# A change to a kernel

A Trainium2 kernel in Tile. Each change is traced through the code before it is run; then its result is given, and at the end why.

## The inputs

From the reference program:

~~~python
D_MODEL = 1024
BATCH = 1
SEQ = 512
DEPTH = 1
D_PLE = 256
EPS = 1e-6
GLA_HEADS = 4
GLA_DK = 64
GLA_DV = 128
GLA_LOWRANK = 16
GLA_TAU = 16.0
GLA_CHUNK = 64
GLA_QK = GLA_HEADS * GLA_DK
GLA_V = GLA_HEADS * GLA_DV
CONV_WIDTH = D_MODEL // 2
CONV_K = 3
D_MIX = GLA_V + CONV_WIDTH
IN_SPLIT_SIZES = (GLA_QK, GLA_QK, GLA_V, GLA_V, GLA_LOWRANK, CONV_WIDTH, CONV_WIDTH, CONV_WIDTH)
D_IN = sum(IN_SPLIT_SIZES)
IN_SPLIT_POINTS = tuple(int(c) for c in np.cumsum(IN_SPLIT_SIZES)[:-1])
N_GROUPS = 4
EXPERTS_PER_GROUP = 4
N_EXPERTS = N_GROUPS * EXPERTS_PER_GROUP
TOP_K = 2
D_EXPERT = D_MODEL // 2
kernel_name = "hymba_gla_shortconv_hiermoe_ple"
_drawn_inputs = setup_inputs
def setup_inputs(seed: int = 0) -> dict:
    key = jax.random.key(seed)
    ks = jax.random.split(key, 24)
    f32 = jnp.float32
    def nrm(k, shape, scale):
        return jax.random.normal(k, shape, f32) * scale
    def gain(k, shape):
        return 1.0 + 0.02 * jax.random.normal(k, shape, f32)
    L = DEPTH
    return {
        "x": nrm(ks[0], (BATCH, SEQ, D_MODEL), 1.0),
        "p": nrm(ks[1], (DEPTH, BATCH, SEQ, D_PLE), 1.0),
        "g_mix": gain(ks[2], (L, D_MODEL)),
        "w_in": nrm(ks[3], (L, D_MODEL, D_IN), D_MODEL ** -0.5),
        "w_gla_gate": nrm(ks[4], (L, GLA_LOWRANK, GLA_QK), GLA_LOWRANK ** -0.5),
        "b_gla_gate": nrm(ks[5], (L, GLA_QK), 0.1),
        "g_gla_out": gain(ks[6], (L, GLA_DV)),
        "w_conv": nrm(ks[7], (L, CONV_K, CONV_WIDTH), CONV_K ** -0.5),
        "w_out": nrm(ks[8], (L, D_MIX, D_MODEL), D_MIX ** -0.5),
        "g_moe": gain(ks[9], (L, D_MODEL)),
        "w_group": nrm(ks[10], (L, D_MODEL, N_GROUPS), D_MODEL ** -0.5),
        "b_group": nrm(ks[11], (L, N_GROUPS), 0.01),
        "w_router": nrm(ks[12], (L, D_MODEL, N_EXPERTS), D_MODEL ** -0.5),
        "b_router": nrm(ks[13], (L, N_EXPERTS), 0.01),
        "w_exp_gate": nrm(ks[14], (L, N_EXPERTS, D_MODEL, D_EXPERT), D_MODEL ** -0.5),
        "w_exp_up": nrm(ks[15], (L, N_EXPERTS, D_MODEL, D_EXPERT), D_MODEL ** -0.5),
        "w_exp_down": nrm(ks[16], (L, N_EXPERTS, D_EXPERT, D_MODEL), D_EXPERT ** -0.5),
        "g_ple": gain(ks[17], (L, D_MODEL)),
        "w_ple_gate": nrm(ks[18], (L, D_MODEL, D_MODEL), D_MODEL ** -0.5),
        "w_ple_proj": nrm(ks[19], (L, D_PLE, D_MODEL), D_PLE ** -0.5),
        "g_final": gain(ks[20], (D_MODEL,)),
    }
def setup_inputs(seed=0):
    import zlib
    import numpy as np
    out = dict(_drawn_inputs(seed))
    spreads = {}
    factors = {'b_gla_gate': 2.73,
     'g_gla_out': 5.081,
     'g_moe': 3.58,
     'b_group': 4.377,
     'b_router': 8.0,
     'g_ple': 8.0,
     'g_final': 2.952}
    for name, (base, spread) in spreads.items():
        noise = np.random.default_rng([zlib.crc32(name.encode()), seed]).standard_normal(out[name].shape)
        drawn = base * np.exp(spread * noise) if base else spread * noise
        out[name] = __import__('jax').numpy.asarray(drawn.astype(out[name].dtype))
    for name, factor in factors.items():
        out[name] = (out[name] * factor).astype(out[name].dtype)
    return out
~~~

## The kernel

This version passes the check below. Parts that the changes do not touch are left out, as marked.

~~~python
from contextlib import ExitStack
import concourse.bass as bass
import concourse.tile as tile
from concourse import mybir
from concourse.masks import make_identity
from concourse._compat import with_exitstack
F32 = mybir.dt.float32
F32R = mybir.dt.float32r
BF16 = mybir.dt.bfloat16
I32 = mybir.dt.int32
U8 = mybir.dt.uint8
AF = mybir.ActivationFunctionType
OP = mybir.AluOpType
AX = mybir.AxisListType
PSUM = bass.MemoryType.PSUM
P = 128
S = 512
D = 1024
NT = S // P
NK = D // P
NP = 2
DK = 64
DV = 128
RANK = 16
TAU = 16.0
NE = 16
NG = 4
EPG = 4
DE = 512
DPLE = 256
EPS = 1e-6
OUT_OF_RANGE = 4096.0
CAP = 88
CH = 2112
HALF = 512
REST = (0,) * 8 + (2,) * 4 + (6,) * 4
CAPS = (6,) * 12 + (5,) * 4
def merged(main, side):
    done = 0
    for i, step in enumerate(main):
        step()
        while done < (i + 1) * len(side) // len(main):
            side[done]()
            done += 1
class Stream:
    def __init__(self, nc, pool, cap):
        self.nc, self.hl, self.cap, self.rest, self.held = nc, pool, cap, 0, []
        self.free, self.specs, self.loaded, self.ready, self.live = [], [], [], [], 0
    def add_slots(self, pool, n):
        self.free += [(pool, f"raw{i}") for i in range(n)]
        self.load()
    def add(self, src, r0, nk, c0, cn, c1=None, c1n=0, gain=None):
        self.specs.append((src, r0, nk, c0, cn, c1, c1n, gain))
    def slot(self, cols, dt=F32):
        at = self.free.pop(0)
        return at, at[0].tile([P, cols], dt, tag=at[1], name=at[1])
    def give(self, at):
        if len(self.held) < self.rest:
            self.held.append(at)
        else:
            while len(self.held) > self.rest:
                self.free.append(self.held.pop(0))
            self.free.append(at)
        self.load()
    def load(self, n=99, parts=1, eng=None):
        eng = eng or self.nc.sync
        while n and self.free and self.specs:
            n -= 1
            spec = self.specs.pop(0)
            if callable(spec):
                spec()
                continue
            src, r0, nk, c0, cn, c1, c1n, gain = spec
            w = cn + c1n
            at, raw = self.slot(nk * w)
            v = raw.rearrange("p (k c) -> p k c", k=nk)
            rows = src[r0:r0 + nk * P, :].rearrange("(k p) c -> p k c", p=P)
            for i in range(parts):
                ks = slice(nk // parts * i, nk // parts * (i + 1))
                eng.dma_start(v[:, ks, :cn], rows[:, ks, c0:c0 + cn])
                if c1n:
                    eng.dma_start(v[:, ks, cn:], rows[:, ks, c1:c1 + c1n])
            self.loaded += [(raw, nk // 2, w, 0, None, gain), (raw, nk // 2, w, 1, at, gain)]
    def split(self, hi=None, lo=None, eng=None, later=False):
        eng = eng or self.nc.vector
        raw, n, w, i, at, gain = self.loaded.pop(0)
        if hi is None:
            hi = self.hl.tile([P, n * w], F32R, tag="hi", name="hi")
            lo = self.hl.tile([P, n * w], F32R, tag="lo", name="lo")
# ... lines 90 to 101 left out
        def rest():
            for lo_ in los:
                lo_()
            if at is not None:
                self.give(at)
# ... lines 107 to 110 left out
    def pump(self, n=1, eng=None):
        while n and self.loaded and self.live < self.cap:
            self.split(eng=eng)
            self.live += 1
            n -= 1
    def take(self):
        if not self.ready:
            assert self.live < self.cap
            self.pump()
        return self.ready.pop(0)
    def done(self, n=1):
        self.live -= n
@with_exitstack
def hymba_layer(ctx, tc, x, p, g_mix, w_in, w_gla_gate, b_gla_gate, g_gla_out, w_conv, w_out,
# ... lines 125 to 129 left out
    ve, se, pe, ge, sy = nc.vector, nc.scalar, nc.tensor, nc.gpsimd, nc.sync
    ctx.enter_context(tc.manual_schedule())
    def pool(stack, name, bufs, **kw):
        return stack.enter_context(tc.tile_pool(name=name, bufs=bufs, **kw))
# ... lines 134 to 140 left out
    h2d = dram.tile([S, D], F32, name="h2d")
    xd = dram.tile([S + P, D], F32, name="xd")
    def mm_ps(name):
        return ps.tile([P, HALF], F32, tag="mm", name=name)
    def aux_ps(name):
        return psa.tile([P, HALF], F32, tag="aux", name=name)
    def half(i):
        return slice(i * HALF, (i + 1) * HALF)
    def tok(t):
        return slice(t * P, (t + 1) * P)
    W = Stream(nc, hlp, 6)
    def add_columns(src, c0, c1=None, c1n=0, gain=None):
        for i in range(2):
            W.add(src, HALF * i, 4, c0, HALF, c1, c1n, gain if gain is None else gain[:, 4 * i:4 * i + 4])
    xt = [ring.tile([P, 2 * D], F32, tag=f"x{i}", name=f"xs{i}") for i in range(2)]
    def X(t):
        return xt[t // 2][:, (t % 2) * D:(t % 2 + 1) * D]
    ident = consts.tile([P, P], F32, name="ident")
    ones = consts.tile([P, P], F32, name="ones")
    neghalf = consts.tile([P, 1], F32, name="neghalf")
    epst = consts.tile([P, 1], F32, name="epst")
    gmoe = consts.tile([P, D], F32, name="gmoe")
    cst = consts.tile([P, 40], F32, name="cst")
    wr = consts.tile([P, NK, 20], F32, name="wr")
    brt = consts.tile([P, 20], F32, name="brt")
    lg = consts.tile([P, NT, 20], F32, name="lg")
    later = consts.tile([P, 5, 4, 4], U8, name="later")
    ohg = consts.tile([P, NT, NG], F32, name="ohg")
    Aa, Af = (consts.tile([P, NT, NG, EPG], BF16, name=f"A{i}") for i in range(2))
    key = consts.tile([P, NT, NE], F32, name="key")
    iota1 = consts.tile([P, CAP], BF16, name="iota1")
    vals = consts.tile([P, NT, NE, 5], BF16, name="vals")
    onesb = consts.tile([P, P], BF16, name="onesb")
    trib = consts.tile([P, P], BF16, name="trib")
    rtp = pool(ctx, "rtp", 2)
    def make_routing():
        small_i = dict(allow_small_or_imprecise_dtypes=True)
        ge.iota(iota1, pattern=[[1, CAP]], base=1, channel_multiplier=0, **small_i)
        ge.iota(vals[:, :, :, 0], pattern=[[0, NT], [0, NE]], base=0, channel_multiplier=1, **small_i)
        ge.iota(vals[:, :, :, 1], pattern=[[P, NT], [0, NE]], base=-int(OUT_OF_RANGE), channel_multiplier=0, **small_i)
        ge.memset(onesb, 1.0)
        ge.affine_select(trib, onesb, pattern=[[1, P]], compare_op=OP.is_gt, fill=0.0, base=0, channel_multiplier=-1)
        ge.memset(later, 0.0)
        for j in range(4):
            ge.memset(later[:, :, j, j:], 1.0)
    def norm_rows(v, junk, name):
        s2 = small.tile([P, 2], F32, tag="s2", name="s2" + name)
        se.activation(junk[0], v[:, :HALF], AF.Square, scale=D ** -0.5, accum_out=s2[:, 0:1])
        ve.scalar_tensor_tensor(junk[1], v[:, HALF:], 1.0 / D, v[:, HALF:], op0=OP.mult, op1=OP.mult,
                                accum_out=s2[:, 1:2])
        m = small.tile([P, 1], F32, tag="ms", name="ms" + name)
        ve.scalar_tensor_tensor(m, s2[:, 0:1], EPS, s2[:, 1:2], op0=OP.add, op1=OP.add)
        r = small.tile([P, 1], F32, tag="rstd", name="rs" + name)
        ge.tensor_tensor(r, m, neghalf, op=OP.pow)
        return r
    def bcast(dst, vec, n, eng=ge):
        eng.dma_start(dst, bass.AP(tensor=vec.tensor, offset=vec.offset, ap=[[0, P], [1, n]]))
# ... lines 198 to 204 left out
    def t2k(name, dt=F32):
        return t2.tile([P, HALF], dt, tag="t2", name=name)
    def txk(name, dt=F32):
        return tx.tile([P, HALF], dt, tag="tx", name=name)
    hTh = hp.tile([P, NK, S], F32R, name="hTh")
    hTl = hp.tile([P, NK, S], F32R, name="hTl")
# ... lines 211 to 216 left out
    def load_x(t):
        for i in range(2):
            sy.dma_start(X(t)[:, half(i)], x[tok(t), half(i)])
    load_x(0)
    rows = mc.tile([P, P], F32, name="rows")
    wg = mc.tile([RANK, 256], F32, name="wg")
    ve.memset(rows, 0.0)
    def load_row(eng, r0, vec):
        n = vec.shape[-1] // P
        eng.dma_start(rows[r0:r0 + n, :], vec[0].rearrange("(k p) -> k p", p=P))
# ... lines 227 to 243 left out
    def small_loads():
        ge.dma_start(wr[:, :, 0:4], w_group[0].rearrange("(k p) c -> p k c", p=P))
        ge.dma_start(wr[:, :, 4:20], w_router[0].rearrange("(k p) c -> p k c", p=P))
        bcast(brt[:, 0:4], b_group[0], 4)
        bcast(brt[:, 4:20], b_router[0], 16)
        bcast(gmoe, g_moe[0], D)
    bgla, ggla, wcv = cst[:, 8:10], cst[:, 10:11], cst[:, 11:23]
    def make_cst(a, b_):
        pt = aux_ps(f"pt_rows{a}")
        pe.transpose(pt[:, :b_], rows[:b_, :], ident[:b_, :b_])
        ve.tensor_copy(cst[:, a:b_], pt[:, a:b_])
    def warm(n, pw):
        for _ in range(n):
            pe.matmul(pw[:, :P], ones, ones, start=True, stop=True)
    pw = mm_ps("pw")
    def fold_gain():
        for k in range(NK):
            ge.tensor_scalar(wr[:, k, :], wr[:, k, :], cst[:, 23 + k:24 + k], None, op0=OP.mult)
    xn, rin = {}, {}
    def norm_in(t):
        xn[t] = junk = [txk(f"xn{t}_{i}") for i in range(2)]
        rin[t] = norm_rows(X(t)[:, :], junk, f"mix{t}")
    def scale_in(t):
        junk, r = xn[t], rin[t]
        se.mul(junk[0], X(t)[:, half(0)], r)
        ve.tensor_scalar(junk[1], X(t)[:, half(1)], r, None, op0=OP.mult)
    def tr_in(t):
        for i in range(2):
            pk = aux_ps(f"pk{t}_{i}")
            for k in range(4):
                pe.transpose(pk[:, tok(k)], xn[t][i][:, tok(k)], ident)
            pv = pk.rearrange("p (k t) -> p k t", k=4)
            dh, dl = hTh[:, 4 * i:4 * i + 4, tok(t)], hTl[:, 4 * i:4 * i + 4, tok(t)]
            se.copy(dh, pv)
            ve.tensor_sub(dl, pv, dh.bitcast(F32))
    masks = {b: mc.tile([P, P // 2], U8, name=f"mask{b}") for b in (1, 2, 4, 8, 16, 32, 64)}
    cmask = txk("cmask").rearrange("p (c t) -> p c t", t=P)
    def make_masks():
        mi, mj, mxo, mgt = (txk(f"mi{i}", I32)[:, :P] for i in range(4))
        ge.iota(mi, pattern=[[0, P]], base=0, channel_multiplier=1)
        ge.iota(mj, pattern=[[1, P]], base=0, channel_multiplier=0)
        ve.tensor_tensor(mxo, mi, mj, op=OP.bitwise_xor)
        ve.tensor_tensor(mgt, mj, mi, op=OP.is_gt)
        ve.tensor_tensor(mxo, mxo, mgt, op=OP.mult)
        for b, m_ in masks.items():
            ve.tensor_scalar(m_.rearrange("p (n b) -> p n b", b=b),
                             mxo.rearrange("p (n u b) -> p n u b", u=2, b=b)[:, :, 1, :], float(b), None, op0=OP.is_ge)
        ge.memset(cmask, 1.0)
        ge.memset(cmask[:, :, 0:1], 0.0)
    vt = []
    aT = txk("aT")[:RANK, :]
    at_ = [mc.tile([P, RANK], F32, name=f"at{t}") for t in range(NT)]
    def va_mm(t, pp, ks):
        for k in ks:
            wh, wl = va[k]
            for n, (a, b_) in enumerate(((hTh, wh), (hTh, wl), (hTl, wh))):
                for i in range(2):
                    pe.matmul(pp[i][:, :264], a[:, k, tok(t)], b_[:, i * 264:(i + 1) * 264],
                              start=(k + n == 0), stop=(k == NK - 1 and n == 2))
    def va_out(t, pp):
        v_ = t2k(f"v{t}")
        ve.tensor_copy(at_[t], pp[1][:, 248:264])
        se.copy(v_[:, :264], pp[0][:, :264])
        ve.tensor_copy(v_[:, 264:], pp[1][:, :248])
        vt.append(v_)
    def a_tr(t, pa):
        pe.transpose(pa[:RANK, tok(t)], at_[t], ident)
    pp = {}
    def va_half(t, i):
        if i == 0:
            pp[t] = [mm_ps(f"va{t}_{j}") for j in range(2)]
        va_mm(t, pp[t], range(4 * i, 4 * i + 4))
        if i:
            va_out(t, pp[t])
# ... lines 318 to 371 left out
    def qk_out(c, pq):
        d_ = t2k(f"qkT{c}")
        if c < 2:
            se.mul(d_, pq, DK ** -0.5)
        else:
            se.copy(d_, pq)
        (qT if c < 2 else kT).append(d_)
    dc = {}
    def decay1(pr):
        pz = aux_ps(f"pz{pr}")
        pe.matmul(pz, wg[:, tok(pr)], aT, start=True, stop=True)
        ab, m = dc[pr] = txk(f"ab{pr}"), txk(f"m{pr}")
        se.activation(ab, pz, AF.Abs, bias=bgla[:, pr:pr + 1])
        ve.tensor_scalar(m, pz, bgla[:, pr:pr + 1], 0.0, op0=OP.add, op1=OP.min)
    def decay2(pr):
        ab, m = dc[pr]
        se.activation(ab, ab, AF.Exp, scale=-1.0)
        se.activation(ab, ab, AF.Ln, bias=ones[:, 0:1])
        ve.tensor_sub(m, m, ab)
        cu = t2k(f"cum{pr}")
        ve.tensor_tensor_scan(cu, cmask.rearrange("p c t -> p (c t)"), m, 0.0, op0=OP.mult, op1=OP.add)
        cum.append(cu)
    def a_all():
        pa = aux_ps("pa")
        for t in range(NT):
            a_tr(t, pa)
        ve.tensor_copy(aT, pa[:RANK, :])
    qz = [[X(2 * i + pr)[:, half(1)].rearrange("p (c h t) -> p c h t", h=2, t=64) for pr in range(NP)]
          for i in range(2)]
    two = mc.tile([P, 2], F32, name="two")
    def zero_q():
        for i in range(2):
            for pr in range(NP):
                ge.memset(qz[i][pr][0:64, :, 1, :], 0.0)
                ge.memset(qz[i][pr][64:128, :, 0, :], 0.0)
        ge.memset(two, 0.0)
        ge.memset(two[0:64, 0:1], 1.0)
        ge.memset(two[64:128, 1:2], 1.0)
    merged(proj_steps([f"qk{j}" for j in range(4)], qk_out),
           [a_all, zero_q, lambda: decay1(0), lambda: decay1(1), lambda: decay2(0), lambda: decay2(1)])
    scs = ring.tile([P, 2 * D], F32, tag="raw3", name="scs")
# ... lines 413 to 416 left out
    def lview(z, b):
        return z.rearrange("p (g u b) -> p g u b", u=2, b=b)
    def later_half(z, b):
        return z.rearrange("p (c n u b) -> p c n u b", c=NT, u=2, b=b)[:, :, :, 1, :]
    def lev_sub(b):
        fac[b] = []
        for pr in range(NP):
            Fq = txk(f"F{b}_{pr}")
            cv, fv = lview(cum[pr], b), lview(Fq, b)
            ref = cv[:, :, 0, b - 1:b].to_broadcast([P, S // (2 * b), b])
            ge.tensor_tensor(fv[:, :, 0, :], ref, cv[:, :, 0, :], op=OP.subtract)
            ge.tensor_tensor(fv[:, :, 1, :], cv[:, :, 1, :], ref, op=OP.subtract)
            fac[b].append(Fq)
    def lev_exp(b):
        for Fq in fac[b]:
            se.activation(Fq, Fq, AF.Exp, scale=1.0 / TAU)
    def lev_mul(b):
        R = qz[lv.index(b) % 2]
        for pr in range(NP):
            fv = lview(fac[b][pr], b)
            ve.tensor_mul(fv[:, :, 0, :], fv[:, :, 0, :], lview(kT[pr], b)[:, :, 0, :])
            for hf in range(2):
                hs = slice(64 * hf, 64 * hf + 64)
                ve.tensor_mul(R[pr][hs, :, hf, :].rearrange("p c (n b) -> p c n b", b=b),
                              later_half(fac[b][pr][hs], b), later_half(qT[pr][hs], b))
    def scores(b, cc):
        R = qz[lv.index(b) % 2]
        pl = aux_ps(f"pl{b}_{cc}").rearrange("p (c h t) -> p c h t", c=2, t=64)
        for i in range(2):
            c = 2 * cc + i
            for pr in range(NP):
                pe.matmul(pl[:, i, 2 * pr:2 * pr + 2, :], fac[b][pr][:, tok(c)], R[pr][:, c], start=True, stop=True)
        for i in range(2):
            n = 64 // b
            ve.copy_predicated(sc[2 * cc + i].rearrange("p h (n u b) -> p h n u b", u=2, b=b)[:, :, :, 1, :],
                               masks[b].rearrange("p (n b) -> p n b", b=b)[:, None].to_broadcast([P, 4, n, b]),
                               pl[:, i].rearrange("p h (n b) -> p h n b", b=b))
    qk = {}
    def diag_mul(pr):
        qk[pr] = txk(f"qkd{pr}")
        ge.tensor_tensor(qk[pr], qT[pr], kT[pr], op=OP.mult)
    def diag(cc):
        pd = aux_ps(f"pdg{cc}")
        for i in range(2):
            for pr in range(NP):
                pe.matmul(pd[:, 4 * i + 2 * pr:4 * i + 2 * pr + 2], qk[pr][:, tok(2 * cc + i)], two, start=True, stop=True)
        for i in range(2):
            ve.tensor_tensor(sc[2 * cc + i], idb, pd[:, 4 * i:4 * i + 4, None].to_broadcast([P, 4, P]), op=OP.mult)
    qE, kE, El = [], [], []
    def state_exp(pr):
        e = txk(f"Ec{pr}")
        se.activation(e, cum[pr], AF.Exp, scale=1.0 / TAU)
        qE.append(e)
        kd = txk(f"kd{pr}")
        cv, kdv = (z.rearrange("p (c t) -> p c t", t=P)[:, :3] for z in (cum[pr], kd))
        ge.tensor_tensor(kdv, cv[:, :, P - 1:P].to_broadcast([P, 3, P]), cv, op=OP.subtract)
        se.activation(kdv, kdv, AF.Exp, scale=1.0 / TAU)
        kE.append(kdv)
    def state_mul(pr):
        e = qE[pr]
        El.append(mc.tile([P, NT], F32, name=f"el{pr}"))
        ve.tensor_copy(El[pr], e.rearrange("p (c t) -> p c t", t=P)[:, :, P - 1])
        ve.tensor_mul(e, e, qT[pr])
        ve.tensor_mul(kE[pr], kE[pr], kT[pr].rearrange("p (c t) -> p c t", t=P)[:, :3])
    Sst = [mc.tile([P, DV], F32, name=f"S{pr}") for pr in range(NP)]
    kdT = {}
    def k_tr(c):
        pk = aux_ps(f"pkd{c}")
        for pr in range(NP):
            pe.transpose(pk[:, tok(pr)], kE[pr][:, c, :], ident)
        kdT[c] = mw.tile([P, 256], F32, tag="kdT", name=f"kdT{c}")
        ve.tensor_copy(kdT[c], pk[:, :256])
    to, po_ = [], {}
    def o_mm(c):
        po = po_[c] = [aux_ps(f"po{c}_{hf}") for hf in range(2)]
        for pr in range(NP):
            for hf in range(2):
                h = 2 * pr + hf
                hs = slice(64 * hf, 64 * hf + 64)
                o_ = po[hf][:, tok(pr)]
                pe.matmul(o_, vt[c][:, tok(h)], sc[c][:, h, :], start=True, stop=(c == 0))
                if c:
                    pe.matmul(o_, Sst[pr][hs, :], qE[pr][hs, tok(c)], start=False, stop=True)
        to.append(X(c)[:, half(1)])
        for hf in range(2):
            ve.tensor_copy(to[c][:, 256 * hf:256 * hf + 256], po[hf][:, :256])
    def state(c):
        pd = aux_ps(f"pd{c}")
        for h in range(4):
            hs = slice(64 * (h % 2), 64 * (h % 2) + 64)
            pe.matmul(pd[hs, tok(h // 2)], kdT[c][:, h * DK:(h + 1) * DK], vt[c][:, tok(h)], start=True, stop=True)
        for pr in range(NP):
            ds_ = pd[:, tok(pr)]
            if c == 0:
                ve.tensor_copy(Sst[pr], ds_)
            else:
                ve.scalar_tensor_tensor(Sst[pr], Sst[pr], El[pr][:, c:c + 1], ds_, op0=OP.mult, op1=OP.add)
    osq = {}
    def o_sq(c):
        osq[c] = txk(f"sq{c}")
        se.activation(osq[c], to[c], AF.Square)
    def o_ms(c):
        pm = aux_ps(f"pm{c}")
        pe.matmul(pm, ones, osq[c], start=True, stop=True)
        se.activation(osq[c], pm, AF.Ln, scale=1.0 / DV, bias=epst)
        se.activation(osq[c], osq[c], AF.Exp, scale=-0.5)
    def o_out(c):
        ve.scalar_tensor_tensor(to[c], to[c], ggla, osq[c], op0=OP.mult, op1=OP.mult)
# ... lines 525 to 527 left out
        def first(j=j, b=b):
            scores(b, 0)
            if j + 2 < len(lv):
                lev_exp(lv[j + 2])
            if j + 1 < len(lv):
                lev_mul(lv[j + 1])
        def second(j=j, b=b):
            scores(b, 1)
            if j + 3 < len(lv):
                lev_sub(lv[j + 3])
# ... lines 538 to 545 left out
    def c_out(i, pj):
        cT.append(X(i)[:, half(0)])
        se.copy(cT[i], pj)
    cus = []
    def u_out(i, pj):
        cus.append(mw.tile([P, S + 2], F32, tag="cu", name=f"cu{i}", bufs=4))
        ge.memset(cus[i][:, 0:2], 0.0)
        ve.tensor_mul(cus[i][:, 2:], pj, cT[i])
    def conv(i):
        cu, w_ = cus[i], [wcv[:, j * 4 + i:j * 4 + i + 1] for j in range(3)]
        ve.tensor_scalar(cT[i], cu[:, 2:], w_[2], None, op0=OP.mult)
        ve.scalar_tensor_tensor(cT[i], cu[:, 1:S + 1], w_[1], cT[i], op0=OP.mult, op1=OP.add)
        ve.scalar_tensor_tensor(cT[i], cu[:, 0:S], w_[0], cT[i], op0=OP.mult, op1=OP.add)
    y01, yc23 = {}, {}
    def y_tiles():
        y01["c"] = ring.tile([P, 2 * D], F32R, tag="raw3", name="yc01")
        y01["g"] = ring.tile([P, 2 * D], F32R, tag="raw4", name="yg01")
        for n in "hl":
            yc23[n] = [t2k(f"yc23{n}{i}", F32R) for i in range(2)]
    def conv_dst(i, n):
        return (y01["c"][:, (n == "l") * D + 256 * i:(n == "l") * D + 256 * (i + 1)],
                yc23[n][i // 2][:, 256 * (i % 2):256 * (i % 2 + 1)])
    def b_lo(i):
        for j in range(2):
            hi, lo = conv_dst(i, "h")[j], conv_dst(i, "l")[j]
            ve.tensor_sub(lo, cT[i][:, 256 * j:256 * (j + 1)], hi.bitcast(F32))
            for t in range(2):
                yTh[4 + i, 2 * j + t], yTl[4 + i, 2 * j + t] = hi[:, tok(t)], lo[:, tok(t)]
    def b_out(i, pj):
        ve.tensor_mul(cT[i], pj, cT[i])
        for j in range(2):
            se.copy(conv_dst(i, "h")[j], cT[i][:, 256 * j:256 * (j + 1)])
        if i:
            b_lo(i - 1)
        if i == 3:
            b_lo(3)
    sgs = []
    def g_out(i, pj):
        sgs.append(t2k(f"sg{i}"))
        se.activation(sgs[i], pj, AF.Silu)
    def gla_out(t):
        for i in range(4):
            tv = to[t][:, tok(2 * (i % 2) + i // 2)]
            ge.tensor_tensor(tv, tv, sgs[i][:, tok(t)], op=OP.mult)
    def gla_split(t):
        if t < 2:
            yh, yl = (y01["g"][:, (2 * t + n) * HALF:(2 * t + n + 1) * HALF] for n in range(2))
        else:
            yh, yl = (t2k(f"yg{t}{n}", F32R) for n in "hl")
        se.copy(yh, to[t])
        ve.tensor_sub(yl, to[t], yh.bitcast(F32))
        for i in range(4):
            j = 2 * (i % 2) + i // 2
            yTh[i, t], yTl[i, t] = yh[:, tok(j)], yl[:, tok(j)]
    def nop():
        pass
    W.specs += [lambda: read_p(), lambda: keep(pTt, F32R)]
    W.add(w_ple_proj[0], 0, 2, 0, D)
    add_columns(w_exp_gate[0, 0], 0)
    for e in range(NE):
# ... lines 606 to 610 left out
        for ci in range(2):
            W.add(w_exp_down[0, e], 0, 4, HALF * ci, HALF)
    sy.dma_start(xd[S:], x[:P])
    merged(proj_steps([f"pC{i}" for i in range(4)], c_out), gla[:12])
# ... lines 615 to 623 left out
    def keep(tiles, dt):
        tiles.append(W.slot(2 * D, dt))
    def read_p():
        at, pi = W.slot(NT * DPLE)
        pi = pi.rearrange("p (t c) -> p t c", t=NT)
        sy.dma_start(pi, p.rearrange("(t p) c -> p t c", p=P))
        pin.extend((at, pi))
    def p_tr(k):
        pv = pTt[0][1].rearrange("p (k t) -> p k t", k=4)
        pt = aux_ps(f"ppt{k}")
        for t in range(NT):
            pe.transpose(pt[:, tok(t)], pin[1][:, t, tok(k)], ident)
        hh, hl = pv[:, k], pv[:, 2 + k]
        se.copy(hh, pt)
        ve.tensor_sub(hl, pt, hh.bitcast(F32))
        pT.append((hh, hl))
        if k == 1:
            W.give(pin[0])
# ... lines 642 to 655 left out
    def ple_out(i):
        t, ci = divmod(i, 2)
        prj_[t, ci] = prjs[t // 2][1][:, half(2 * (t % 2) + ci)]
        se.copy(prj_[t, ci], pps_[i])
# ... lines 660 to 681 left out
    def x1_tr(t, i):
        pt = mm_ps(f"px_{t}_{i}")
        for k in range(4):
            pe.transpose(pt[:, tok(k)], X(t)[:, i * HALF + k * P:i * HALF + (k + 1) * P], ident)
        x1T[t, i] = mw.tile([P, HALF], F32, tag="cu", name=f"x1T{t}{i}", bufs=4)
        se.copy(x1T[t, i], pt)
    def square0(t):
        h2[t] = h2[0] if t == 3 else [t2k(f"h2_{t}_{i}") for i in range(2)]
        s2m[t] = small.tile([P, 2], F32, tag="s2", name=f"s2moe{t}")
        se.activation(h2[t][0], X(t)[:, half(0)], AF.Square, scale=D ** -0.5, accum_out=s2m[t][:, 0:1])
    def square1(t):
        v = X(t)[:, half(1)]
        ve.scalar_tensor_tensor(h2[t][1], v, 1.0 / D, v, op0=OP.mult, op1=OP.mult, accum_out=s2m[t][:, 1:2])
        m = small.tile([P, 1], F32, tag="ms", name=f"msmoe{t}")
        ve.scalar_tensor_tensor(m, s2m[t][:, 0:1], EPS, s2m[t][:, 1:2], op0=OP.add, op1=OP.add)
        rs_moe[t] = small.tile([P, 1], F32, tag="rstd", name=f"rsmoe{t}")
        ge.tensor_tensor(rs_moe[t], m, neghalf, op=OP.pow)
    def norm_moe(t):
        for i in range(2):
            ve.scalar_tensor_tensor(h2[t][i], X(t)[:, half(i)], rs_moe[t], gmoe[:, half(i)],
                                    op0=OP.mult, op1=OP.mult)
            sy.dma_start(h2d[tok(t), half(i)], h2[t][i])
    plog = {}
    def logits(t, ks=range(NK)):
        if 0 in ks:
            plog[t] = mm_ps(f"plog{t}")
        pl = plog[t]
        for k in ks:
            pe.matmul(pl[:, :20], x1T[t, k // 4][:, tok(k % 4)], wr[:, k, :], start=(k == 0), stop=(k == NK - 1))
        if NK - 1 in ks:
            ve.scalar_tensor_tensor(lg[:, t, :], pl[:, :20], rs_moe[t], brt, op0=OP.mult, op1=OP.add)
    def route(t):
        lv_ = lg[:, t, :].rearrange("p (s j) -> p s j", j=4)
        one, two = lv_[:, :, :, None].to_broadcast([P, 5, 4, 4]), lv_[:, :, None, :].to_broadcast([P, 5, 4, 4])
        gt = rtp.tile([P, 5, 4, 4], F32, tag="gt", name=f"gt{t}")
        geq = rtp.tile([P, 5, 4, 4], F32, tag="geq", name=f"geq{t}")
        ve.tensor_tensor(gt, one, two, op=OP.is_gt)
        ve.tensor_tensor(geq, one, two, op=OP.is_ge)
        ve.copy_predicated(gt, later, geq)
        won = rtp.tile([P, 5, 4], F32, tag="won", name=f"won{t}")
        ve.tensor_reduce(won, gt, axis=AX.X, op=OP.add)
        og = ohg[:, t, :]
        ve.tensor_scalar(og, won[:, 0, :], 3.5, None, op0=OP.is_gt)
        ogb = og[:, :, None].to_broadcast([P, NG, EPG])
        ve.scalar_tensor_tensor(Aa[:, t], won[:, 1:5, :], 2.5, ogb, op0=OP.is_gt, op1=OP.mult)
        ve.scalar_tensor_tensor(Af[:, t], won[:, 1:5, :], 3.5, ogb, op0=OP.is_gt, op1=OP.mult)
    def rank(t):
        pr_ = mm_ps(f"prank{t}")
        av = Aa.rearrange("p t g e -> p t (g e)")
        for u in range(t + 1):
            pe.matmul(pr_[:, :NE], trib if u == t else onesb, av[:, u], start=(u == 0), stop=(u == t))
        ve.scalar_tensor_tensor(key[:, t], pr_[:, :NE], 1.0, av[:, t], op0=OP.add, op1=OP.mult)
        for e in range(2):
            ve.tensor_scalar(oh01[e][:, t, :], iota1, key[:, t, e:e + 1], None, op0=OP.is_equal)
    oh01 = [rtp.tile([P, NT, CAP], BF16, name=f"oh{i}", bufs=1) for i in range(2)]
    toki = rtp.tile([CAP, NE], I32, name="toki", bufs=1)
    rowi = rtp.tile([CAP, NE], I32, name="rowi", bufs=1)
    sw = rtp.tile([CAP, NE], F32, name="sw", bufs=1)
    pslot = rtp.tile([P, 1], F32, name="pslot", bufs=1)
    ge.iota(pslot, pattern=[[0, 1]], base=S, channel_multiplier=1, allow_small_or_imprecise_dtypes=True)
    def slots(e, oh, vals, toki, rowi, sw, name, c0=0, c1=5, fill=False):
        pi = aux_ps(f"pslot{name}_{c0}")
        for t in range(NT):
            pe.matmul(pi[:CAP, c0:c1], oh[:, t, :], vals[:, t, e, c0:c1], start=(t == 0), stop=(t == NT - 1))
        if c0 == 0:
            sv = small.tile([CAP, 1], F32, tag="sv", name="sv" + name)
            ve.tensor_reduce(sv, pi[:CAP, 0:2], axis=AX.X, op=OP.add)
            if fill:
                ve.tensor_scalar(toki[:, e:e + 1], sv, OUT_OF_RANGE, S - 1.0, op0=OP.add, op1=OP.min)
            else:
                ve.tensor_scalar(toki[:, e:e + 1], sv, OUT_OF_RANGE, None, op0=OP.add)
            ve.tensor_scalar(rowi[:, e:e + 1], sv, OUT_OF_RANGE, pslot[:CAP], op0=OP.add, op1=OP.min)
        if c1 == 5:
            ve.tensor_reduce(sw[:, e:e + 1], pi[:CAP, 2:5], axis=AX.X, op=OP.add)
    cmaxi = rtp.tile([P, 1], I32, name="cmaxi", bufs=1)
    cw = [rtp.tile([P, NT], F32, name=f"cw{i}", bufs=1) for i in range(2)]
    def fullest():
        cmax = rtp.tile([P, 1], F32, name="cmax", bufs=1)
        ve.tensor_reduce(cmax, pcnt[:, :NE], axis=AX.X, op=OP.max)
        ve.tensor_copy(cmaxi, cmax)
    wt = []
    sec = rtp.tile([P, NT, NE], BF16, name="sec", bufs=1)
    def weights():
        gl, el = lg[:, :, 0:4], lg[:, :, 4:20]
        gm = rtp.tile([P, NT], F32, name="gm", bufs=1)
        ve.tensor_reduce(gm, gl, axis=AX.X, op=OP.max)
        d_ = rtp.tile([P, NT, 4], F32, name="d_", bufs=1)
        ve.tensor_tensor(d_, gl, gm[:, :, None].to_broadcast([P, NT, 4]), op=OP.subtract)
        se.activation(d_, d_, AF.Exp)
        m = [rtp.tile([P, NT], F32, name=f"m{i}", bufs=1) for i in range(2)]
        wt.extend((d_, m))
        wt.append(rtp.tile([P, 5, 4, 4], F32, tag="gt", name="c_").rearrange("p a b c -> p (a b c)")[:, :NT * NE].rearrange("p (t e) -> p t e", t=NT))
        s_ = rtp.tile([P, 5, 4, 4], F32, tag="geq", name="s_").rearrange("p a b c -> p (a b c)")[:, :NT * NE].rearrange("p (t e) -> p t e", t=NT)
        wt.append(s_)
        for m_, a_ in zip(m, (Af.rearrange("p t g e -> p t (g e)"), sec)):
            ve.tensor_tensor(s_, el, a_, op=OP.mult)
            ve.tensor_reduce(m_, s_, axis=AX.X, op=OP.add)
        ve.tensor_sub(m[1], m[1], m[0])
        se.activation(m[1], m[1], AF.Exp)
    def weights2():
        d_, m, c_, s_ = wt
        z_ = rtp.tile([P, NT], F32, name="z_", bufs=1)
        ve.tensor_reduce(z_, d_, axis=AX.X, op=OP.add)
        ve.scalar_tensor_tensor(z_, m[1], 1.0, z_, op0=OP.add, op1=OP.mult)
        ve.reciprocal(cw[0], z_)
        ve.tensor_mul(cw[1], cw[0], m[1])
        for d2, a_, c2 in ((c_, Af.rearrange("p t g e -> p t (g e)"), cw[0]), (s_, sec, cw[1])):
            ve.tensor_tensor(d2, a_, c2[:, :, None].to_broadcast([P, NT, NE]), op=OP.mult)
        ve.tensor_tensor(c_, c_, s_, op=OP.add)
        for j in range(2, 5):
            ve.tensor_copy(vals[:, :, :, j], c_)
# ... lines 793 to 828 left out
    W.done(4)
    lo0 = W.split(later=True)
    x1_tr(t, 1)
    square1(t)
# ... lines 833 to 837 left out
    logits(t, range(4, NK))
    lo1 = W.split(later=True)
    ple(1)
    ple_out(0)
    ple(2)
    route(t)
    ple_out(1)
    rank(t)
    ve.tensor_tensor(sec, Aa.rearrange("p t g e -> p t (g e)"), Af.rearrange("p t g e -> p t (g e)"),
                     op=OP.subtract)
    ple_out(2)
    for e in range(2):
        slots(e, oh01[e], vals, toki, rowi, sw, f"{e}", 0, 2, fill=True)
    pcnt = mm_ps("pcnt")
    for t in range(NT):
        pe.matmul(pcnt[:, :NE], onesb, Aa.rearrange("p t g e -> p t (g e)")[:, t], start=(t == 0), stop=(t == NT - 1))
    fullest()
    lo2 = W.split(later=True)
    lo1()
    mx.close()
    mo = pool(ctx, "mo", 1, reuse_waits="tile")
    rt = pool(ctx, "rt", 1, reuse_waits="tile")
    moe = ctx.enter_context(ExitStack())
    ohp = pool(moe, "ohp", 2, reuse_waits="tile")
    w2 = pool(moe, "w2", 3, reuse_waits="tile")
    xe = [mo.tile([P, D], F32, name=f"xe{i}") for i in range(2)]
    ye = [mo.tile([P, D], F32, name=f"ye{i}") for i in range(2)]
    def w2k(name, dt=F32):
        return w2.tile([P, HALF], dt, tag="w2", name=name)
    def one_hot(e, key, name, eng=ve):
        oh = ohp.tile([P, NT, CAP], BF16, tag="oh", name="oh" + name)
        for t in range(NT):
            eng.tensor_scalar(oh[:, t, :], iota1, key[:, t, e:e + 1], None, op0=OP.is_equal)
        return oh
    def gather(x_, idx):
        ge.indirect_dma_start(out=x_, out_offset=None, in_=h2d,
                              in_offset=bass.IndirectOffsetOnAxis(ap=idx, axis=0),
                              bounds_check=S - 1, oob_is_err=False)
    def col(t_, e):
        return t_[:, e:e + 1]
    def split_T(pt, name, n):
        hh, hl = (w2.tile([P, HALF if n > CAP else 4 * CAP], F32R, tag="xT", name=name + c_, bufs=10) for c_ in "hl")
        se.copy(hh[:, :4 * n], pt[:, :4 * n])
        ve.tensor_sub(hl[:, :4 * n], pt[:, :4 * n], hh[:, :4 * n].bitcast(F32))
        return [(hh[:, k * n:(k + 1) * n], hl[:, k * n:(k + 1) * n]) for k in range(4)]
    def transposed(src, name, n=CAP):
        pt = aux_ps("pt_" + name)
        for k in range(4):
            pe.transpose(pt[:, k * n:(k + 1) * n], src[:n, tok(k)], ident[:n, :n])
        return split_T(pt, name, n)
    for e in range(2):
        gather(xe[e][:CAP], col(toki, e))
    W.free += [(ring, f"x{i}") for i in range(2)]
    W.load()
    for i in range(3, 6):
        ple(i)
    weights()
    for i in range(3, 6):
        ple_out(i)
    se.preload_act_table_set("silu_and_others")
    lo2()
    xT = transposed(xe[0][:, half(0)], "xT0a") + transposed(xe[0][:, half(1)], "xT0b")
    for i in range(6, 8):
        ple(i)
        ple_out(i)
    weights2()
    def mm3(dst, xT, ws, k0, nk):
        for i, (wh, wl) in enumerate(ws):
            k = k0 + i
            xh, xl = xT[k]
            for n, (a, b_) in enumerate(((xh, wh), (xh, wl), (xl, wh))):
                pe.matmul(dst, a, b_, start=(k + n == 0), stop=(k == nk - 1 and n == 2))
    def stream_mm(dst, xT, nk, then=(), ahead=True):
        then = dict(then)
        for h in range(nk // 2):
            mm3(dst, xT, W.take(), 2 * h, nk)
            W.done()
            if h in then:
                then[h]()
            if ahead:
                W.pump()
    def scatter(y_, idx):
        ge.indirect_dma_start(out=xd, out_offset=bass.IndirectOffsetOnAxis(ap=idx, axis=0), in_=y_, in_offset=None,
                              bounds_check=S + P - 1, oob_is_err=True, compute_op=OP.add)
    done = {0, 1}
    xTs, hTs, sgs, pgs, pus = {0: xT}, {}, {}, {}, {}
    def silu(e):
        sgs[e] = w2k(f"sg{e}")
        se.activation(sgs[e][:CAP], pgs[e][:CAP], AF.Silu)
    def x_tr(e, i):
        if e < NE:
            xTs.setdefault(e, []).extend(transposed(xe[e % 2][:, half(i)], f"xT{e}_{i}"))
    def slots_oh(e):
        if e < NE and e not in oh:
            oh[e] = one_hot(e, key, f"{e}")
    def slots_mm(e):
        if e < NE and e not in done:
            done.add(e)
            slots(e, oh[e], vals, toki, rowi, sw, f"{e}")
    def rows_of(e):
        if e < NE:
            gather(xe[e % 2][:CAP], col(toki, e))
    def times_up(e):
        ve.tensor_mul(sgs[e][:CAP], sgs[e][:CAP], pus[e][:CAP])
    def h_tr(e):
        hTs[e] = transposed(sgs[e], f"hT{e}")
    def overflow(free_x):
        many = nc.values_load(cmaxi[0:1, 0:1], min_val=0, max_val=S)
        with tc.If(many > CAP, preferred_fallthrough_block=False):
            with tc.For_i(0, NE, 1) as ei:
                ke = rt.tile([P, NT], F32, name="ke")
                ve.tensor_copy(ke, key[:, :, bass.ds(ei, 1)].rearrange("p t o -> p (t o)"))
                va_ = rt.tile([P, NT, 5], BF16, name="va_")
                ve.tensor_copy(va_, vals[:, :, bass.ds(ei, 1), :].rearrange("p t o c -> p t (o c)"))
                def product(dst, xT, w, c0, wks):
                    rows_ = w[0, bass.ds(ei, 1)].rearrange("o r c -> (o r) c")
                    for k in range(xT.shape[-1] // CAP):
                        wk = wks[k % len(wks)]
                        sy.dma_start(wk, rows_[k * P:(k + 1) * P, c0:c0 + HALF])
                        pe.matmul(dst, xT[:, k * CAP:(k + 1) * CAP], wk, start=(k == 0),
                                  stop=(k == xT.shape[-1] // CAP - 1))
                def turned(dst, src):
                    pt = aux_ps("pt_v")
                    for k in range(4):
                        pe.transpose(pt[:, k * CAP:(k + 1) * CAP], src[:, tok(k)], ident[:CAP, :CAP])
                    ve.tensor_copy(dst, pt[:, :4 * CAP])
                xr, xv, hv, yv = xe[free_x], ye[0][:, :8 * CAP], ye[0][:, :4 * CAP], ye[1][:CAP]
                sv, wa, wb = xr[:CAP, :HALF], xr[:, HALF:], ye[0][:, HALF:]
                for rep in range(1, -(-S // CAP)):
                    kb = rt.tile([P, NT], F32, name="kb")
                    ve.tensor_scalar(kb, ke, float(-CAP * rep), None, op0=OP.add)
                    tk, rw = rt.tile([CAP, 1], I32, name="tk"), rt.tile([CAP, 1], I32, name="rw")
                    wv = rt.tile([CAP, 1], F32, name="wv")
                    slots(0, one_hot(0, kb[:, :, None], f"v{rep}"), va_[:, :, None, :], tk, rw, wv, f"v{rep}")
                    ge.memset(xr, 0.0)
                    gather(xr[:CAP], tk)
                    for i in range(2):
                        turned(xv[:, 4 * CAP * i:4 * CAP * (i + 1)], xr[:CAP, half(i)])
                    pgv, puv = mm_ps("pgv"), mm_ps("puv")
                    product(pgv[:CAP], xv, w_exp_gate, 0, [wa])
                    product(puv[:CAP], xv, w_exp_up, 0, [wa])
                    se.activation(sv, pgv[:CAP], AF.Silu)
                    ve.tensor_mul(sv, sv, puv[:CAP])
                    turned(hv, sv)
                    for ci in range(2):
                        pdv = mm_ps("pdv")
                        product(pdv[:CAP], hv, w_exp_down, HALF * ci, [wa, wb])
                        ve.tensor_scalar(yv[:, half(ci)], pdv[:CAP], wv, None, op0=OP.mult)
                    scatter(yv, rw)
    ohT = rt.tile([CAP, S], F32R, name="ohT")
    cwl = rt.tile([P, NT], F32, name="cwl")
    ohl = []
    def last_one_hot():
        ohl.append(w2.tile([P, 4 * CAP], F32, tag="xT", name="ohl", bufs=10))
        for t in range(NT):
            ve.tensor_scalar(ohl[0][:, t * CAP:(t + 1) * CAP], iota1, key[:, t, NE - 1:NE], None, op0=OP.is_equal)
    def last_one_hot_tr():
        pt = aux_ps("pt_ohl")
        for t in range(NT):
            pe.transpose(pt[:CAP, tok(t)], ohl[0][:, t * CAP:(t + 1) * CAP], ident)
        se.copy(ohT, pt[:CAP])
        a0, a1 = Af[:, :, NG - 1, EPG - 1], sec[:, :, NE - 1]
        c0 = rt.tile([P, NT], F32, name="cwl0")
        ve.tensor_mul(c0, cw[0], a0)
        ve.tensor_mul(cwl, cw[1], a1)
        ve.tensor_add(cwl, cwl, c0)
    def last_y(pd, ci):
        yh, yl = (yslot[0][1][:CAP, (2 * ci + i) * HALF:(2 * ci + i + 1) * HALF] for i in range(2))
        se.copy(yh, pd[:CAP])
        ylast.append((yh, yl))
        return lambda: ve.tensor_sub(yl, pd[:CAP], yh.bitcast(F32))
    def last_add(t, ci):
        pz = aux_ps(f"pz{t}_{ci}")
        for n, y_ in enumerate(ylast[ci]):
            pe.matmul(pz, ohT[:, tok(t)], y_, start=(n == 0), stop=(n == 1))
        x_ = X(t)[:, half(ci)]
        ve.scalar_tensor_tensor(x_, pz, cwl[:, t:t + 1], x_, op0=OP.mult, op1=OP.add)
    def read_x(t):
        if t % 2 == 0:
            xt[t // 2] = W.slot(2 * D)[1]
        sy.dma_start(X(t), xd[tok(t)])
# ... lines 1019 to 1023 left out
    for e in range(2):
        slots(e, oh01[e], vals, toki, rowi, sw, f"{e}", 2, 5)
    overflow(0)
    oh = {2: one_hot(2, key, "2", ve)}
    for e in range(NE - 1):
        W.rest, W.cap = REST[e], CAPS[e]
        pus[e] = mm_ps(f"pu{e}")
        if e == 0:
            then = {0: lambda: (slots_mm(2), rows_of(2), slots_oh(3)), 1: lambda: x_tr(1, 0), 2: lambda: x_tr(1, 1),
                    3: lambda: (times_up(0), slots_mm(3), rows_of(3), slots_oh(4))}
        else:
            then = {3: lambda: (times_up(e), slots_oh(e + 4))}
        stream_mm(pus[e][:CAP], xTs[e], NK, then)
        pgs[e + 1] = mm_ps(f"pg{e + 1}")
        then = {1: lambda: h_tr(e), 3: lambda: silu(e + 1)}
        if e == NE - 2:
            then[3] = lambda: (silu(e + 1), se.preload_act_table_set("sigmoid_and_others"))
        stream_mm(pgs[e + 1][:CAP], xTs[e + 1], NK, then)
        for ci in range(2):
            pd = mm_ps(f"pd{e}_{ci}")
            y_ = ye[e % 2][:CAP, half(ci)]
            if ci == 0:
                first = last_one_hot if e == NE - 4 else lambda: slots_mm(e + 4)
                then = {0: first, 1: lambda: se.activation(y_, pd[:CAP], AF.Copy, scale=sw[:, e:e + 1])}
            else:
                then = {0: lambda: (x_tr(e + 2, 0), last_one_hot_tr() if e == NE - 4 else None),
                        1: lambda: (se.activation(y_, pd[:CAP], AF.Copy, scale=sw[:, e:e + 1]), x_tr(e + 2, 1), rows_of(e + 4))}
            stream_mm(pd[:CAP], hTs[e], 4, then, ahead=(e < NE - 2 or ci == 0))
        scatter(ye[e % 2][:CAP], col(rowi, e))
    e = NE - 1
    W.rest = 0
    W.cap = 6
    W.free += W.held
    W.held = []
    add_columns(w_ple_gate[0], 0, gain=cst[:, 31:39])
    W.specs[1:1] = [lambda: keep(yslot, F32R), lambda: read_x(0), lambda: read_x(1)]
    add_columns(w_ple_gate[0], HALF, gain=cst[:, 31:39])
    W.specs += [lambda: keep(hilo, F32R), lambda: keep(hilo, F32R), lambda: read_x(2), lambda: read_x(3)]
    W.specs.append(lambda: bcast(gmoe, g_final, D, sy))
    W.load()
    W.pump(2)
    pus[e] = mm_ps(f"pu{e}")
    stream_mm(pus[e][:CAP], xTs[e], NK, {3: lambda: times_up(e)}, ahead=False)
    W.pump(1)
    h_tr(e)
    W.pump(2)
    wq = [[], []]
    pds = [mm_ps(f"pd{e}_{ci}") for ci in range(2)]
    for ci in range(2):
        for h in range(2):
            mm3(pds[ci][:CAP], hTs[e], W.take(), 2 * h, 4)
# ... lines 1075 to 1077 left out
    def f2k(name, dt=F32):
        return f2.tile([P, HALF], dt, tag="f2", name=name)
    x2T, rp = {}, {}
    def x2_tr(t, ci, later=False):
        pt = aux_ps(f"px2_{t}_{ci}")
        for k in range(4):
            pe.transpose(pt[:, tok(k)], X(t)[:, ci * HALF + k * P:ci * HALF + (k + 1) * P], ident)
        hh, hl = f2k(f"x2h{t}_{ci}", F32R), f2k(f"x2l{t}_{ci}", F32R)
        se.copy(hh, pt)
        x2T.setdefault(t, []).extend((hh[:, tok(k)], hl[:, tok(k)]) for k in range(4))
        if later:
            return lambda: ve.tensor_sub(hl, pt, hh.bitcast(F32))
        ve.tensor_sub(hl, pt, hh.bitcast(F32))
    def norm_gate(t):
        junk = [(xe + ye)[t][:, half(i)] for i in range(2)]
        rp[t] = norm_rows(X(t)[:, :], junk, f"ple{t}")
    def gate(t, ci, at=()):
        at = dict(at)
        pg = mm_ps(f"pgate{t}_{ci}")
        for k in range(NK):
            if k in at:
                at[k]()
            mm3(pg, [None] * k + x2T[t][k:], wq[ci][k:k + 1], k, NK)
        sg = f2k(f"gate{t}_{ci}")
        se.activation(sg, pg, AF.Sigmoid, scale=rp[t])
        ve.tensor_mul(sg, sg, prj_[t, ci])
        x_ = X(t)[:, half(ci)]
        ve.tensor_add(x_, x_, sg)
    def final(t):
        j_ = (xe + ye)[t]
        r = norm_rows(X(t)[:, :], [j_[:, half(i)] for i in range(2)], f"fin{t}")
        for i in range(2):
            ve.scalar_tensor_tensor(j_[:, half(i)], X(t)[:, half(i)], r, gmoe[:, half(i)], op0=OP.mult, op1=OP.mult)
            sy.dma_start(out[tok(t), half(i)], j_[:, half(i)])
    wlo = [W.split(later=True)]
    ylo = last_y(pds[0], 0)
    wlo.append(W.split(later=True))
    wlo[0]()
    ylo()
    last_add(0, 0)
    ylo = last_y(pds[1], 1)
    x2lo = x2_tr(0, 0, later=True)
    ylo()
    x2lo()
# ... lines 1122 to 1125 left out
    def second():
        lo = x2_tr(0, 1, later=True)
        wlo = [W.split(later=True) for _ in range(2)]
        lo()
        for lo_ in wlo:
            lo_()
        for h in range(2):
            wq[0].extend(W.take())
    def third():
        norm_gate(0)
        last_add(1, 0)
        last_add(1, 1)
    def more(h):
        if h < 2:
            W.pump(1)
            wq[1].extend(W.take())
        else:
            c_ = slice((h - 2) * D, (h - 1) * D)
            W.split(hilo[0][1][:, c_], hilo[1][1][:, c_])
            wq[1].extend(W.ready.pop(0))
# ... lines 1146 to 1161 left out
    sq = small.tile([P, 4], F32, tag="sq", name="sq", bufs=1)
    xg, j_ = (xe + ye)[t - 1], (xe + ye)[t]
    def weighted(i):
        c = cols[i]
        se.activation(j_[:, c], X(t)[:, c], AF.Square, scale=D ** -0.5, accum_out=sq[:, i:i + 1])
        ge.tensor_tensor(xg[:, c], X(t)[:, c], gmoe[:, c], op=OP.mult)
# ... lines 1168 to 1184 left out
    m = small.tile([P, 1], F32, tag="ms", name="ms_last")
    ve.scalar_tensor_tensor(m, sq[:, 2:3], EPS, sq[:, 3:4], op0=OP.add, op1=OP.add)
    r = small.tile([P, 1], F32, tag="rstd", name="rs_last")
    ge.tensor_tensor(r, m, neghalf, op=OP.pow)
# ... lines 1189 to 1193 left out
_INS = ['x', 'p', 'g_mix', 'w_in', 'w_gla_gate', 'b_gla_gate', 'g_gla_out', 'w_conv', 'w_out', 'g_moe', 'w_group',
        'b_group', 'w_router', 'b_router', 'w_exp_gate', 'w_exp_up', 'w_exp_down', 'g_ple', 'w_ple_gate',
        'w_ple_proj', 'g_final']
_OUTS = [((1, 512, 1024), 'float32')]
def kernel(**inputs):
    import numpy as _np
    import concourse.bacc as _bacc
    from concourse.bass_utils import run_bass_kernel_spmd as _run
    nc = _bacc.Bacc("TRN2", target_bir_lowering=False, num_devices=1)
    arrays, args = {}, []
    for name in _INS:
        a = _np.ascontiguousarray(inputs[name])
        arrays[f"in_{name}_dram"] = a
        args.append(nc.dram_tensor(f"in_{name}_dram", a.shape, mybir.dt.from_np(a.dtype), kind="ExternalInput").ap())
    for i, (shape, dtype) in enumerate(_OUTS):
        dt = mybir.dt.from_np(_np.dtype(dtype))
        args.append(nc.dram_tensor(f"out_{i}_dram", shape, dt, kind="ExternalOutput").ap())
# ... lines 1211 to 1215 left out
~~~

## The check

Each version is built for the chip and then run in the instruction-level simulator with its race detector on. The run must end, and the outputs must be finite and agree with the reference within bounds. A version can fail by a data race, a semaphore race, a deadlock, NaN or inf, wrong values, a read of memory that it has not written, or a refusal by the build. The simulator fills memory that was never written with NaN and refuses most reads of bytes that still belong to an earlier tile. Tile gives a tile its slot at its first write; tiles of one tag take their slots in the order in which the code first writes them, while other ready work may be reordered; a deadlock over slots is found when the kernel is built.

## Change 1, to the kernel above

~~~diff
--- before.py
+++ after.py
@@ -734,8 +734,10 @@
         for e in range(2):
             ve.tensor_scalar(oh01[e][:, t, :], iota1, key[:, t, e:e + 1], None, op0=OP.is_equal)
     oh01 = [rtp.tile([P, NT, CAP], BF16, name=f"oh{i}", bufs=1) for i in range(2)]
-    toki = rtp.tile([CAP, NE], I32, name="toki", bufs=1)
-    rowi = rtp.tile([CAP, NE], I32, name="rowi", bufs=1)
+    toki = rtp.tile([P, NE], I32, name="toki", bufs=1)
+    rowi = rtp.tile([P, NE], I32, name="rowi", bufs=1)
+    for i_ in (toki, rowi):
+        ge.memset(i_, int(OUT_OF_RANGE))
     sw = rtp.tile([CAP, NE], F32, name="sw", bufs=1)
     pslot = rtp.tile([P, 1], F32, name="pslot", bufs=1)
     ge.iota(pslot, pattern=[[0, 1]], base=S, channel_multiplier=1, allow_small_or_imprecise_dtypes=True)
@@ -747,10 +749,10 @@
             sv = small.tile([CAP, 1], F32, tag="sv", name="sv" + name)
             ve.tensor_reduce(sv, pi[:CAP, 0:2], axis=AX.X, op=OP.add)
             if fill:
-                ve.tensor_scalar(toki[:, e:e + 1], sv, OUT_OF_RANGE, S - 1.0, op0=OP.add, op1=OP.min)
+                ve.tensor_scalar(toki[:CAP, e:e + 1], sv, OUT_OF_RANGE, S - 1.0, op0=OP.add, op1=OP.min)
             else:
-                ve.tensor_scalar(toki[:, e:e + 1], sv, OUT_OF_RANGE, None, op0=OP.add)
-            ve.tensor_scalar(rowi[:, e:e + 1], sv, OUT_OF_RANGE, pslot[:CAP], op0=OP.add, op1=OP.min)
+                ve.tensor_scalar(toki[:CAP, e:e + 1], sv, OUT_OF_RANGE, None, op0=OP.add)
+            ve.tensor_scalar(rowi[:CAP, e:e + 1], sv, OUT_OF_RANGE, pslot[:CAP], op0=OP.add, op1=OP.min)
         if c1 == 5:
             ve.tensor_reduce(sw[:, e:e + 1], pi[:CAP, 2:5], axis=AX.X, op=OP.add)
     cmaxi = rtp.tile([P, 1], I32, name="cmaxi", bufs=1)
@@ -862,6 +864,8 @@
     w2 = pool(moe, "w2", 3, reuse_waits="tile")
     xe = [mo.tile([P, D], F32, name=f"xe{i}") for i in range(2)]
     ye = [mo.tile([P, D], F32, name=f"ye{i}") for i in range(2)]
+    for y_ in ye:
+        ge.memset(y_[64:], 0.0)
     def w2k(name, dt=F32):
         return w2.tile([P, HALF], dt, tag="w2", name=name)
     def one_hot(e, key, name, eng=ve):
@@ -886,7 +890,7 @@
             pe.transpose(pt[:, k * n:(k + 1) * n], src[:n, tok(k)], ident[:n, :n])
         return split_T(pt, name, n)
     for e in range(2):
-        gather(xe[e][:CAP], col(toki, e))
+        gather(xe[e], col(toki, e))
     W.free += [(ring, f"x{i}") for i in range(2)]
     W.load()
     for i in range(3, 6):
@@ -918,7 +922,7 @@
                 W.pump()
     def scatter(y_, idx):
         ge.indirect_dma_start(out=xd, out_offset=bass.IndirectOffsetOnAxis(ap=idx, axis=0), in_=y_, in_offset=None,
-                              bounds_check=S + P - 1, oob_is_err=True, compute_op=OP.add)
+                              bounds_check=S + P - 1, oob_is_err=False, compute_op=OP.add)
     done = {0, 1}
     xTs, hTs, sgs, pgs, pus = {0: xT}, {}, {}, {}, {}
     def silu(e):
@@ -936,7 +940,7 @@
             slots(e, oh[e], vals, toki, rowi, sw, f"{e}")
     def rows_of(e):
         if e < NE:
-            gather(xe[e % 2][:CAP], col(toki, e))
+            gather(xe[e % 2], col(toki, e))
     def times_up(e):
         ve.tensor_mul(sgs[e][:CAP], sgs[e][:CAP], pus[e][:CAP])
     def h_tr(e):
@@ -1049,7 +1053,7 @@
                 then = {0: lambda: (x_tr(e + 2, 0), last_one_hot_tr() if e == NE - 4 else None),
                         1: lambda: (se.activation(y_, pd[:CAP], AF.Copy, scale=sw[:, e:e + 1]), x_tr(e + 2, 1), rows_of(e + 4))}
             stream_mm(pd[:CAP], hTs[e], 4, then, ahead=(e < NE - 2 or ci == 0))
-        scatter(ye[e % 2][:CAP], col(rowi, e))
+        scatter(ye[e % 2], col(rowi, e))
     e = NE - 1
     W.rest = 0
     W.cap = 6
~~~

### Trace

1. The hunks, in order.
- Hunk 1: `toki` and `rowi` grow from `[CAP, NE]` to `[P, NE]` int32 in `rtp`; a GpSimd memset fills both with 4096.
- Hunk 2: `slots` writes `toki[:CAP, e:e + 1]` and `rowi[:CAP, e:e + 1]`; the overflow tiles `tk`, `rw` (`[CAP, 1]`) pass through the same lines.
- Hunk 3: GpSimd zeroes partitions 64..127 of `ye[0]` and `ye[1]` (pool `mo`).
- Hunk 4: the first two gathers write all 128 partitions of `xe[0]`, `xe[1]` with 128 indices.
- Hunk 5: `scatter` into `xd` takes `oob_is_err=False`.
- Hunk 6: `rows_of(e)` gathers into the whole `xe[e % 2]`.
- Hunk 7: the loop's scatter reads the whole `ye[e % 2]` with 128 indices from `rowi`.

2. Hunk 1, space and operand. Each row holds 16 × 4 = 64 bytes per partition before and after; only the partition count changes. The memset target is SBUF, which GpSimd may write, and `int(OUT_OF_RANGE)` is the integer 4096 for an int32 tile. Its neighbour on GpSimd is `ge.iota(pslot, ...)`, a different tile. The memset is now the first write of both tiles, and each has its own tag with `bufs=1`, so no slot is waited for.

3. Hunk 2, index values. For a filled slot, `sv` = partition + 128·t − 4096, so `toki` = token number in 0..511. For an empty slot, `sv` = 0.
- e = 0, 1 (`fill=True`): `toki` = min(4096, 511) = 511.
- e = 2..15: `toki` = 4096.
- `rowi` = min(4096, 512 + p) = 512 + p, at most 599 for p = 87.
Rows 88..127 of every column keep 4096 from the memset. Is the VectorE write ordered after the GpSimd memset? Both are writes to one tile outside any critical section, and Tile tracks write-after-write through the tile's access history. `tk[:CAP, 0:1]` and `rw[:CAP, 0:1]` cover those tiles exactly, so the overflow call keeps its shapes.

4. Hunk 4, the first gathers. `gather(xe[e], col(toki, e))` pairs a `[128, 1024]` destination with a `[128, 1]` index column. `slots(e, ..., 0, 2, fill=True)` wrote rows 0..87 before it. With `bounds_check=S - 1` = 511, rows 0..87 are all in range and land; rows 88..127 carry 4096 and are skipped under `oob_is_err=False`. So `xe[0][88:]` and `xe[1][88:]` receive no data and still lie over bytes freed by `mx.close()`.

5. Who reads those 40 rows? `transposed` reads `src[:n, tok(k)]` with n = 88, for `xT0a`, `xT0b` and every `x_tr`. In `overflow`, `ge.memset(xr, 0.0)` covers the whole of `xe[0]` before `turned` or `wa` use it. Later, `junk = [(xe + ye)[t][:, half(i)] ...]` is an output of `norm_rows` on all 128 partitions, and `final` writes `j_[:, half(i)]` before `sy.dma_start(out[...], j_[...])`. In `weighted`, `j_[:, c]` and `xg[:, c]` are destinations too. Each printed use of rows 88..127 is thus a write first. Lines 1146–1161, 1168–1184 and 1189–1193 are left out.

6. Hunk 6, the loop by hand. At e = 0, `rows_of(2)` follows `slots_mm(2)` and writes `xe[0]`; `rows_of(3)` follows `slots_mm(3)` and `x_tr(1, 1)` and writes `xe[1]`. At e = 5, `slots_mm(9)` runs at ci = 0 and `rows_of(9)` at ci = 1, after `x_tr(7, 1)` has read `xe[1]`. At e = 11, `rows_of(15)` is the last gather; at e = 12 the guard `e < NE` stops it. Skipped rows below 88 keep finite data, first written through `fill=True`. The wider destination can only add dependencies on earlier accesses of rows 88..127, all traced before it, so it forms no cycle.

7. Hunk 3 with hunk 7: is all of `ye` written before the scatter names it as source? The memset writes partitions 64..127, a start on a quadrant edge, all 1024 columns. At e = 0, `se.activation(y_, pd[:CAP], AF.Copy, scale=sw[:, e:e + 1])` writes rows 0..87 of half 0 and half 1. The union is 0..127, complete before `scatter(ye[0], col(rowi, 0))`. The same holds for `ye[1]` at e = 1. Rows 64..87 are written twice, memset then activation, in trace order, which Tile orders as write-after-write. The memset waits for earlier readers of the reused bytes (`reuse_waits="tile"`); these were traced before it, and the gathers behind it on GpSimd are delayed, not blocked for ever.

8. If the overflow branch runs, `wb = ye[0][:, HALF:]` leaves finite weights in rows 88..127 of `ye[0]`. Their indices are 4096 and are dropped, so nothing reaches `xd`.

9. Hunk 5 and 7, the destination. `bounds_check=S + P - 1` = 639, and `xd` has 640 rows. Rows 0..87 index tokens or spare rows 512..599, which `sy.dma_start(xd[S:], x[:P])` initialised. Rows 88..127 index 4096 > 639; the old flag would have raised an error, and hunk 5 turns that into a skip. The Trainium skill, page "DMA: Bandwidth & Descriptors", warns that a destination index repeated in one scatter loses all but one addend. The repeated value here is only 4096, which writes nothing; the in-range indices stay unique, since each slot holds one token or its own 512 + p. How the simulator treats repeated skipped indices, the Trainium skill does not say; the printed bound excludes them from any write.

10. Columns used: e = 0..14 of `rowi`. Columns 0, 1 come from the early `slots`, 2 and 3 from trip 0, and e + 4 from `slots_mm(e + 4)`; at e = 12 `last_one_hot` replaces a call for 16 that the guard would drop. Each column is filled before its scatter. The scatters of trips 0, 1, … 14 all name `xd` as output, so Tile chains them on completion, which is the wait that the same skill page demands between accumulating DMAs. `scatter(yv, rw)` keeps 88 rows with in-range indices and is unaffected by the flag.

11. Weighing. No fault certain on every schedule was found. The values added to `xd` and the rows gathered equal those of the earlier version. The riskiest new access is the scatter's read of `ye[e % 2][88:128]`, closed by `ge.memset(y_[64:], 0.0)`; next come the 40 extra indices, closed by `ge.memset(i_, int(OUT_OF_RANGE))` with `oob_is_err=False`. A small residual risk lies in the skip handling of an accumulating scatter and in the unwritten rows of `xe`. The version is expected to pass.

Verdict before the run: it passes the check (chance of passing: 84 in 100).

### Result

The version passed the check. It also gave the right result on a Trainium2 chip.

## Why change 1 passed

A near version read memory that it had not written, or went out of bounds:

~~~text
RuntimeError: Attempt to read data for sbuf tensor ye0_2309 (id: 289) accessed memory that's potentially conflicting with
  - cu1_1251 (line 551, id: 153)
  - cu2_1257 (line 551, id: 154)
  - kdT2_1338 (line 487, id: 164)
  - x1T30_2113 (line 686, 
~~~

From that version to this one:

~~~diff
--- before.py
+++ after.py
@@ -865,4 +865,6 @@
     xe = [mo.tile([P, D], F32, name=f"xe{i}") for i in range(2)]
     ye = [mo.tile([P, D], F32, name=f"ye{i}") for i in range(2)]
+    for y_ in ye:
+        ge.memset(y_[64:], 0.0)
     def w2k(name, dt=F32):
         return w2.tile([P, HALF], dt, tag="w2", name=name)
~~~

The change widens the scatter's source from `ye[e % 2][:CAP]` to the whole tile, while the expert loop writes only `ye[e % 2][:CAP, half(ci)]`, rows 0..87. The 40 rows 88..127 were the weak place. The passing kernel above never named them as a source here; its `[:CAP]` slice protected it.

`ge.memset(y_[64:], 0.0)` writes rows 64..127 under the tile's own name, so the activation's rows 0..87 and the memset together cover all 128 partitions before the first scatter.

The near version lacks only those two lines. Its message refuses a read of `ye0_2309` as conflicting with `cu1_1251`, `cu2_1257`, `kdT2_1338` and `x1T30_2113`, earlier tiles whose bytes pool `mo` reuses after `mx.close()`. The message names no instruction; the reader is likely `scatter(ye[e % 2], col(rowi, e))` at e = 0.

The rule comes from the check and the message: most reads of bytes that still belong to an earlier tile are refused, and here likely even for rows whose index 4096 exceeds the bound 639. The near version on a chip: not run.

The index memset with `oob_is_err=False` keeps the 40 extra rows out of `xd`; the chip run of this version gave the right result.

The trace in hindsight. Step 7 decided it: it joined the memset's rows 64..127 with the activation's rows 0..87 before `scatter(ye[0], col(rowi, 0))`, the read that the near version likely failed on. Step 1 says loosely that the first gathers write all 128 partitions, which step 4 corrects, since rows 88..127 are skipped. Step 5 left the uses of `xe` and `ye` in unprinted lines open. Step 9 rested on a guess about repeated skipped indices in an accumulating scatter. The result settles both for these inputs: 40 indices of 4096 did no harm in the simulator or on the chip, and the rows 88..127 of `xe` that the gathers skip caused no refused read. No run shows whether the overflow branch of step 8 was taken.

To carry over. When an indirect DMA's SBUF source is widened and the extra rows are disabled by out-of-range indices, check that those rows are still written under the source tile's own name before the DMA, above all in a pool that reuses freed bytes.
